# A change to a kernel

A Trainium2 kernel in raw Bass. Each change is traced through the code before it is run; then its result is given, and at the end why.

## The inputs

From the reference program:

~~~python
D_MODEL = 2048
BATCH = 1
SEQ = 256
DEPTH = 2
N_MIXERS = 2
N_A_LAYERS = (DEPTH + 1) // 2
N_B_LAYERS = DEPTH // 2
DA_HEAD_DIM = 128
DA_HEADS = D_MODEL // (2 * DA_HEAD_DIM)
SW_HEAD_DIM = 64
SW_HEADS = D_MODEL // SW_HEAD_DIM
SW_KV_HEADS = SW_HEADS // 8
SW_GROUP = SW_HEADS // SW_KV_HEADS
SW_QKV_WIDTH = (SW_HEADS + 2 * SW_KV_HEADS) * SW_HEAD_DIM
WINDOW = 128
Q_BLOCK = 128
D_FF = 4 * D_MODEL
ROPE_THETA = 10000.0
LN_EPS = 1e-5
ALPHA = (2 * DEPTH) ** 0.25
BETA = (8 * DEPTH) ** -0.25
N_MOD = 6
kernel_name = "hybrid_diffattn_swa_sink_deepnorm_adaln"
_drawn_inputs = setup_inputs
def setup_inputs(seed: int = 0) -> dict:
    key = jax.random.key(seed)
    ks = jax.random.split(key, 24)
    f32 = jnp.float32
    def nrm(k, shape, s):
        return jax.random.normal(k, shape, f32) * s
    D = D_MODEL
    return {
        "x": nrm(ks[0], (BATCH, SEQ, D), 1.0),
        "c": nrm(ks[1], (BATCH, D), 1.0),
        "w_ada": nrm(ks[2], (DEPTH, D, N_MOD * D), 0.2 * D ** -0.5),
        "b_ada": nrm(ks[3], (DEPTH, N_MOD * D), 0.02),
        "ln_mix_g": 1.0 + nrm(ks[4], (DEPTH, D), 0.02),
        "ln_mix_b": nrm(ks[5], (DEPTH, D), 0.02),
        "ln_mlp_g": 1.0 + nrm(ks[6], (DEPTH, D), 0.02),
        "ln_mlp_b": nrm(ks[7], (DEPTH, D), 0.02),
        "w_up": nrm(ks[8], (DEPTH, D, D_FF), D ** -0.5),
        "w_down": nrm(ks[9], (DEPTH, D_FF, D), BETA * D_FF ** -0.5),
        "a_w_qkv": nrm(ks[10], (N_A_LAYERS, D, 3 * D), D ** -0.5),
        "a_w_o": nrm(ks[11], (N_A_LAYERS, D, D), BETA * D ** -0.5),
        "a_lambda_q1": nrm(ks[12], (N_A_LAYERS, DA_HEAD_DIM), 0.1),
        "a_lambda_k1": nrm(ks[13], (N_A_LAYERS, DA_HEAD_DIM), 0.1),
        "a_lambda_q2": nrm(ks[14], (N_A_LAYERS, DA_HEAD_DIM), 0.1),
        "a_lambda_k2": nrm(ks[15], (N_A_LAYERS, DA_HEAD_DIM), 0.1),
        "a_subln_g": 1.0 + nrm(ks[16], (N_A_LAYERS, 2 * DA_HEAD_DIM), 0.02),
        "b_w_qkv": nrm(ks[17], (N_B_LAYERS, D, SW_QKV_WIDTH), D ** -0.5),
        "b_b_qkv": nrm(ks[18], (N_B_LAYERS, SW_QKV_WIDTH), 0.02),
        "b_sinks": nrm(ks[19], (N_B_LAYERS, SW_HEADS), 0.5),
        "b_w_o": nrm(ks[20], (N_B_LAYERS, D, D), BETA * D ** -0.5),
        "b_b_o": nrm(ks[21], (N_B_LAYERS, D), 0.02),
    }
def setup_inputs(seed=0):
    import zlib
    import numpy as np
    out = dict(_drawn_inputs(seed))
    spreads = {}
    factors = {'a_lambda_q2': 3.091,
     'a_lambda_k2': 3.1,
     'a_subln_g': 22.42,
     'b_b_qkv': 7.227,
     'b_sinks': 8.0,
     'b_b_o': 3.819}
    for name, (base, spread) in spreads.items():
        noise = np.random.default_rng([zlib.crc32(name.encode()), seed]).standard_normal(out[name].shape)
        drawn = base * np.exp(spread * noise) if base else spread * noise
        out[name] = __import__('jax').numpy.asarray(drawn.astype(out[name].dtype))
    for name, factor in factors.items():
        out[name] = (out[name] * factor).astype(out[name].dtype)
    return out
~~~

## The kernel

This version passes the check below. Parts that the changes do not touch are left out, as marked.

~~~python
import math
from contextlib import ExitStack
import numpy as np
import concourse.bass as bass
from concourse import mybir
F32 = mybir.dt.float32
F32R = mybir.dt.float32r
BF16 = mybir.dt.bfloat16
ALU = mybir.AluOpType
ACT = mybir.ActivationFunctionType
AX_X = mybir.AxisListType.X
ds = bass.ds
P = 128
D = 2048
S = 256
NT = S // P
DEPTH = 2
KT = D // P
NC = 512
NCH = D // NC
SUB = 8
SPLITS = 4
RAW = 4
DFF = 4 * D
QUARTERS = DFF // D
HA, DHA = 8, 128
HB, DHB, KVB = 32, 64, 4
THETA = 10000.0
EPS = 1e-5
ALPHA = (2 * DEPTH) ** 0.25
LAM_INIT = 0.8 - 0.6 * math.exp(-0.3 * 0)
SCALE_A = DHA ** -0.5
SCALE_B = DHB ** -0.5
# ... lines 34 to 40 stand in the diff
ADA_SLOW = ([0, 2, 4, 6], [0, 2, 4, 6], [0, 1, 2, 4, 6], [0, 2, 4])
class Count:
    def __init__(self):
        self.n = 0
    def at(self, plus=0, times=1, over=1):
        return ((self.n // over) + plus) * times
class State:
    def __init__(self):
        self.block = Count()
        self.ada = Count()
        self.t0 = Count()
        self.t1 = Count()
        self.rope = Count()
        self.up = Count()
        self.bc = [0, 0]
        self.bc_units = [0, 0]
        self.h = 0
        self.affine = 0
        self.steps = 0
def trunk(nc, x_in, c_in, w_ada, b_ada, ln_mix_g, ln_mix_b, ln_mlp_g, ln_mlp_b, w_up, w_down,
          a_w_qkv, a_w_o, a_lambda_q1, a_lambda_k1, a_lambda_q2, a_lambda_k2, a_subln_g,
          b_w_qkv, b_b_qkv, b_sinks, b_w_o, b_b_o, ident_in, mask_in, rope_a_in, rope_b_in, out):
    with ExitStack() as ctx:
# ... lines 64 to 69 left out
        def sem(name):
            return ctx.enter_context(nc.semaphore(name))
        raw = sb("raw", [P, RAW, 4, NC])
        w_hi = sb("w_hi", [P, SPLITS, 2, NC], F32R)
        w_lo = sb("w_lo", [P, SPLITS, 2, NC], F32R)
        h_hi = sb("h_hi", [P, KT, S], F32R)
        h_lo = sb("h_lo", [P, KT, S], F32R)
        f_at = place[0]
        f_hi = sb("f_hi", [P, KT, S], F32R)
        f_lo = sb("f_lo", [P, KT, S], F32R)
# ... lines 80 to 82 left out
        ada_w = sb("ada_w", [P, ADA_SLOTS, ADA_W])
        acc = sb("acc", [P, 2, ADA_W])
        gate = sb("gate", [P, D])
        bc = sb("bc", [P, 2, 2, NC])
        work = sb("work", [P, 3, NT, NC])
        ident = sb("ident", [P, P])
# ... lines 89 to 95 left out
        lnvec = sb("lnvec", [P, 4, DEPTH, KT])
        bvec = sb("bvec", [P, DEPTH * 6 * KT])
        mod = sb("mod", [P, 8 * KT])
        s1 = sb("s1", [P, KT])
        s2 = sb("s2", [P, KT])
        stats = sb("stats", [P, NT, NCH, 6])
        mv = sb("mv", [P, NT, 2])
        rstd = sb("rstd", [P, 4])
        nmr = sb("nmr", [P, NT])
# ... lines 105 to 109 left out
        R, RR, SQ = work[:, 0], work[:, 1], work[:, 2]
# ... lines 111 to 126 left out
        pair = ctx.enter_context(nc.psum_tensor("pair", [P, 2, NT, NC], F32))
        turn = ctx.enter_context(nc.psum_tensor("turn", [P, 2, 2 * NC], F32))
        T = [turn[:, 0].rearrange("p (k s) -> p k s", s=S), turn[:, 1].rearrange("p (k s) -> p k s", s=S)]
        raw_arrived = [sem(f"raw_arrived{i}") for i in range(RAW)]
        hi_ready = sem("hi_ready")
        lo_ready = sem("lo_ready")
        used = sem("used")
        evacuated = sem("evacuated")
        ada_arrived = [sem(f"ada_arrived{i}") for i in range(ADA_SLOTS)]
        ada_added = sem("ada_added")
        t_full = [sem("t0_full"), sem("t1_full")]
        t_free = [sem("t0_free"), sem("t1_free")]
        roped = sem("roped")
# ... lines 140 to 145 stand in the diff
        rstd_ready = sem("rstd_ready")
        nmr_ready = sem("nmr_ready")
        bc_arrived = [sem("bc_arrived0"), sem("bc_arrived1")]
        bc_free = [sem("bc_free0"), sem("bc_free1")]
        step = sem("step")
# ... lines 151 to 158 left out
        x_affine = sem("x_affine")
        stored = sem("stored")
# ... lines 161 to 169 left out
        den_ready = sem("den_ready")
# ... lines 171 to 176 stand in the diff
            if not (isinstance(value, int) and value <= 0):
                eng.wait_ge(s, value)
# ... lines 179 to 185 left out
        block = ctx.enter_context(nc.Block())
        @block.sync
        def _(sp):
# ... lines 189 to 266 left out
            for i in range(5):
                load_block(lambda q: w_rows(b_w_qkv[0], q * 4 * P, i * NC), ADA_EVEN if i else ADA_EVEN[4:], of)
            for j in range(NCH):
# ... lines 270 to 279 stand in the diff
            def split_hi(n):
                b = st.block
                act.wait_ge(raw_arrived[n // 2], b.at(1, 16))
                act.wait_ge(used, b.at(0, SUB) + n + 1)
                act.activation(w_hi[:, n % SPLITS], raw[:, n // 2, 2 * (n % 2):2 * (n % 2) + 2],
                               ACT.Copy).then_inc(hi_ready, 1)
            def block_done(b):
                act.wait_ge(used, (b + 1) * SUB + SPLITS)
            def block_(before=None, later=None, n0=0, n1=SUB, hooks=None):
                for n in range(n0, n1):
                    split_hi(n)
                    if before and n == 1:
                        before(st.block.at(-1), (st.block.n - 1) % 2)
                    if later and n == later[0]:
                        later[1]()
                    if hooks and n in hooks:
                        hooks[n]()
                if n1 == SUB:
                    st.block.n += 1
# ... lines 299 to 322 left out
            def v_copy(j):
                def run(b, pp):
                    block_done(b)
                    act.activation(v_a[:, :, j * NC:(j + 1) * NC], pair[:, pp], ACT.Copy).then_inc(evacuated, 1)
                return run
            def load_bc(slot, *rows):
                wait(act, bc_free[slot], st.bc[slot])
                for i, (row, n) in enumerate(rows):
                    dst = bc[:, slot].rearrange("p a n -> p (a n)")[:, NC * i:NC * i + n]
                    act.dma_start(dst, row.partition_broadcast(P)).then_inc(bc_arrived[slot], 16)
                st.bc[slot] += 1
# ... lines 334 to 369 stand in the diff
            act.activation(lam[:, 2:4], lam[:, 0:2], ACT.Exp).then_inc(silu_e, 1)
# ... lines 371 to 373 left out
            act.activation(bvec[:].rearrange("p (l k) -> p l k", l=DEPTH), turn[:, 0, 2 * P:4 * P].rearrange("p (l k) -> p l k", l=DEPTH)[:, :, 0:6 * KT],
                           ACT.Copy).then_inc(t_free[0], 1)
# ... lines 376 to 382 stand in the diff
                    block_(before=qk_copy, later=(7, turned_copy(qk_t[:, it * 16 + 4 * i:it * 16 + 4 * i + 4])))
            block_(before=v_copy(0), hooks={0: load_gate_bias(0, 2, 0)})
# ... lines 385 to 415 left out
                def hi(u):
                    j, qt = units[u]
                    act.wait_ge(slots["ot"][0], u + 1)
                    for e in range(2):
                        last = act.activation(h_hi[:, 2 * j + e, qt * P:(qt + 1) * P],
                                              turn[:, 1, NC + e * P:NC + (e + 1) * P], ACT.Copy,
                                              scale=gsub[:, e:e + 1])
                    last.then_inc(oh_ready, 1)
# ... lines 424 to 432 left out
            block_(n1=SPLITS)
            attention_a()
# ... lines 435 to 444 stand in the diff
                for it in range(QUARTERS - 1):
                    for i in range(8):
                        block_(before=up_relu if i < 4 else None, later=(4, up_square(i)) if i < 4 else None)
                for i in range(7):
# ... lines 449 to 461 stand in the diff
                return lambda: load_bc(0, (b_b_qkv[0, j * NC:(j + 1) * NC], NC))
            block_(n0=SPLITS, hooks={5: load_affine(2), 6: load_affine(3), 7: load_qkv_bias(0)})
# ... lines 464 to 473 left out
            def attention_b():
# ... lines 475 to 499 left out
                def hi(u):
                    g, qt = units[u]
                    act.wait_ge(slots["ot"][0], 2 * HA + u + 1)
                    act.activation(h_hi[:, 2 * g:2 * g + 2, qt * P:(qt + 1) * P],
                                   turn[:, 1, NC:NC + 2 * P].rearrange("p (e q) -> p e q", e=2),
                                   ACT.Copy).then_inc(oh_ready, 1)
                for i in range(len(units) + 4):
# ... lines 507 to 509 left out
                        exps(i)
# ... lines 511 to 530 stand in the diff
            def link(ins):
                st.steps += 1
                ins.then_inc(step, 1)
                dve.wait_ge(step, st.steps)
            def split_lo(n):
                dve.wait_ge(hi_ready, st.block.at(0, SUB) + n + 1)
                dve.tensor_tensor(w_lo[:, n % SPLITS], raw[:, n // 2, 2 * (n % 2):2 * (n % 2) + 2],
                                  w_hi[:, n % SPLITS].bitcast(F32), ALU.subtract).then_inc(lo_ready, 1)
# ... lines 539 to 550 left out
            def mod_out(layer, part, slot, half):
                def run():
                    dve.wait_ge(t_full[1], st.t1.at(1))
                    dve.tensor_tensor(mod[:, span(slot * KT + half * 8, 8)], turn[:, 1, 0:8],
                                      bvec[:, span(layer * 6 * KT + part * KT + half * 8, 8)],
                                      ALU.add).then_inc(t_free[1], 1)
                    st.t1.n += 1
                return run
            def gate_out(half, slot=None):
                def run():
                    sl = half if slot is None else slot
                    bc_wait(sl, 1)
                    dve.wait_ge(t_full[1], st.t1.at(1))
                    dve.scalar_tensor_tensor(gate[:, half * ADA_W:(half + 1) * ADA_W], turn[:, 1], 1.0,
                                             bc[:, sl].rearrange("p a n -> p (a n)"),
                                             ALU.add, ALU.add).then_inc(t_free[1], 1)
                    st.t1.n += 1
                    dve.wait_ge(t_free[1], st.t1.at())
                    dve.sem_inc(bc_free[sl], 1)
                return run
# ... lines 571 to 573 left out
            def block_done(b):
                dve.wait_ge(used, (b + 1) * SUB + SPLITS)
            def block_(before=None, later=None, n0=0, n1=SUB, ada=(), hooks=None):
                for n in range(n0, n1):
                    split_lo(n)
                    if before and n == 2:
                        before(st.block.at(-1), (st.block.n - 1) % 2)
                    if later and n == 4:
                        later()
                    for m in ada:
                        if m == n:
                            ada_tile()
                    if hooks and n in hooks:
                        hooks[n]()
                if n1 == SUB:
                    st.block.n += 1
            def over_t(row):
                return row.unsqueeze(1).broadcast_to([P, NT, NC])
            def cols(t, j):
                return t[:, :, j * NC:(j + 1) * NC]
# ... lines 594 to 611 left out
            def down_last(j):
                def run(b, pp):
                    down_add(j)(b, pp)
                    dve.wait_ge(evacuated, b + 3)
                    link(dve.tensor_tensor(cols(y, j), cols(y, j), over_t(gate[:, j * NC:(j + 1) * NC]), ALU.mult))
                    dve.wait_ge(x_affine, st.affine)
                    residual(j)
                return run
            def out_a(j):
                def run(b, pp):
                    block_done(b)
                    dve.tensor_tensor(cols(y, j), pair[:, pp], over_t(gate[:, j * NC:(j + 1) * NC]),
                                      ALU.mult).then_inc(evacuated, 1)
                    dve.wait_ge(evacuated, b + 3)
                    residual(j)
                return run
            def out_b(j):
                def run(b, pp):
                    block_done(b)
                    if j % 2 == 0:
                        bc_wait(j // 2, 1)
                    dve.tensor_tensor(cols(y, j), pair[:, pp], over_t(bc[:, j // 2, j % 2]),
                                      ALU.add).then_inc(evacuated, 1)
                    dve.wait_ge(evacuated, b + 3)
                    if j % 2 == 1:
                        dve.sem_inc(bc_free[j // 2], 1)
                    link(dve.tensor_tensor(cols(y, j), cols(y, j), over_t(gate[:, j * NC:(j + 1) * NC]), ALU.mult))
# ... lines 639 to 644 stand in the diff
                wait(dve, roped, st.rope.at())
                dve.tensor_tensor(R, pair[:, pp], over_t(bc[:, 0, 0]), ALU.add).then_inc(evacuated, 1)
# ... lines 647 to 673 stand in the diff
                    if j >= 2:
                        dve.wait_ge(h_ready, st.h + j - 1)
                    for i in range(4):
                        ins = dve.tensor_scalar(chunk(work[:, 1 + j % 2])[:, i], T[j % 2][:, i],
                                                s1[:, 4 * j + i:4 * j + i + 1], shift[:, 4 * j + i:4 * j + i + 1],
                                                ALU.mult, ALU.add)
# ... lines 680 to 686 stand in the diff
                u(1)
                lo(0)
                u(2)
                lo(1)
                u(3)
# ... lines 692 to 707 stand in the diff
            dve.wait_ge(loads, 16 * 9)
# ... lines 709 to 711 left out
            dve.tensor_reduce(lam[:, 0:2], prod, AX_X, ALU.add).then_inc(lam_in, 1)
# ... lines 713 to 723 left out
            dve.wait_ge(t_free[0], 1)
            st.t0.n += 1
            link(dve.tensor_scalar(gsub[:], cvec[:, 32:34], 1.0 - LAM_INIT, None, ALU.mult))
            for it in range(2):
                for half in range(2):
                    for kt in range(KT):
                        ada_tile()
# ... lines 731 to 737 stand in the diff
                    block_(ada=ADA_FAST[i % 2],
                           hooks={6: mod_out(0, it + 3, it + 2, i // 2)} if i % 2 else None)
# ... lines 740 to 788 left out
                st.h += len(units)
# ... lines 790 to 801 stand in the diff
                    for i in range(8):
                        hooks = {6: mod_out(1, it + it // 2, it + 4, i // 4)} if beside and i % 4 == 3 else None
                        block_(before=down_add(i - 4) if i >= 4 else None, later=up_lo(i) if i < 4 else None,
# ... lines 805 to 816 stand in the diff
            block_(before=qkv_bias, ada=ADA_EVEN, hooks={6: gate_out(1, 1)})
# ... lines 818 to 865 left out
            attention_b()
# ... lines 867 to 878 stand in the diff
            def link(ins):
                st.steps += 1
                ins.then_inc(pstep, 1)
                pool.wait_ge(pstep, st.steps)
# ... lines 883 to 890 stand in the diff
                flat = [t[:, :, 0:n * 2 * half].rearrange("p t (h e) -> p t h e", e=half) for t in (R, RR)]
# ... lines 892 to 896 left out
                last = pool.tensor_tensor(by[1][:, :, :, 1], by[0][:, :, :, 0], tab(1, n), ALU.mult)
# ... lines 898 to 903 left out
            for it in range(8):
                last = rotate(it + 3, it + 3, rope_a, 4, DHA // 2, None)
                last.then_inc(rope_step, 1)
                pool.wait_ge(rope_step, it + 1)
                pool.tensor_tensor(RR, RR, SQ, ALU.add).then_inc(roped, 1)
            for u in range(2 * HA):
                sm = small[:, u % 2]
                pool.wait_ge(ssq_ready, u + 1)
                wait(pool, slots["pv"][1], u - 1)
# ... lines 913 to 922 stand in the diff
                last = rotate(48 + i + 3, T0_B + i, rope_b, 8, DHB // 2, None)
                last.then_inc(rope_step, 1)
                done += 1
                pool.wait_ge(rope_step, done)
                pool.tensor_tensor(RR, RR, SQ, ALU.add).then_inc(roped, 1)
            last = rotate(52 + 3, T0_B + 4, rope_b, 4, DHB // 2, None)
            last.then_inc(rope_step, 1)
            pool.wait_ge(rope_step, done + 1)
            pool.wait_ge(y_clear, 2)
            for a in range(2):
                ins = pool.tensor_tensor(kz[:, :, :, a, a * DHB:(a + 1) * DHB],
                                         RR[:, :, 0:KVB * DHB].rearrange("p t (g e) -> p t g e", g=KVB),
# ... lines 935 to 941 stand in the diff
        def _(pe):
            st = State()
            tcount = (st.t0, st.t1)
            def turn_tile(i, src):
                wait(pe, t_free[i], tcount[i].at())
                for k in range(4):
                    for t in range(NT):
                        mm = pe.transpose(T[i][:, k, t * P:(t + 1) * P], src[:, t, k * P:(k + 1) * P], ident[:])
                mm.then_inc(t_full[i], 1)
# ... lines 951 to 961 left out
            def gate_sum():
# ... lines 963 to 968 left out
                mm.then_inc(t_full[1], 1)
                st.ada.n += KT
                st.t1.n += 1
            def turn_up():
                pe.wait_ge(evacuated, st.block.at(-1) + 3)
                turn_tile(0, R)
            def turn_roped():
# ... lines 976 to 985 stand in the diff
                    if needs and n in needs:
                        needs[n]()
                    for k in range(2):
                        kt = 2 * n + k
                        for t in range(NT):
# ... lines 991 to 993 left out
                            mm = pe.matmul(o, lo[:, kt, at], w_hi[:, n % SPLITS, k], start=False,
                                           stop=kt == KT - 1)
# ... lines 996 to 1010 stand in the diff
            pe.wait_ge(vec_in, 16 * 8)
            pe.wait_ge(silu_ready, 1)
            for i in range(4):
                mm = pe.transpose(turn[:, 0, i * P:(i + 1) * P], R[:, 0, i * P:(i + 1) * P], ident[:])
            mm.then_inc(t_full[0], 1)
            st.t0.n += 1
            pe.wait_ge(x_loaded, 16)
            pe.wait_ge(pstep, 1)
# ... lines 1019 to 1025 stand in the diff
                    hooks = {5: turn_roped}
                    if i % 2:
# ... lines 1028 to 1071 left out
            def turn_out(u, total, base):
                pe.wait_ge(slots["pv"][1], total + 1)
                pe.wait_ge(h_ready, base + u)
                for e in range(2):
                    mm = pe.transpose(turn[:, 1, NC + e * P:NC + (e + 1) * P], on_(u)[:, e * P:(e + 1) * P], ident[:])
                mm.then_inc(slots["ot"][0], 1)
            pe.wait_ge(evacuated, st.block.at(2))
            pe.wait_ge(t_free[0], st.t0.at())
            pe.wait_ge(t_free[1], st.t1.at())
            attention_a()
# ... lines 1082 to 1102 stand in the diff
                for it in range(QUARTERS - 1):
# ... lines 1104 to 1113 stand in the diff
                    hooks[4] = gate_sum
                block_(h_hi, h_lo, hooks=hooks)
            pe.wait_ge(kz_ready, 1)
            for a in range(2):
                wait(pe, t_free[0], st.t0.at())
                for k in range(4):
                    for t in range(NT):
                        mm = pe.transpose(T[0][:, k, t * P:(t + 1) * P], kz[:, t, 2 * a + k // 2, k % 2], ident[:])
                mm.then_inc(t_full[0], 1)
                st.t0.n += 1
            def attention_b():
# ... lines 1125 to 1148 left out
                def values(u):
# ... lines 1150 to 1152 left out
                    for h in range(4):
                        for k in range(qt + 1):
                            mm = pe.matmul(turn[:, 1, h * DHB:(h + 1) * DHB], et_b[u % 2][:, h, k * P:(k + 1) * P],
                                           v_b[:, k, (g // 2) * DHB:(g // 2 + 1) * DHB], start=k == 0, stop=k == qt)
                    mm.then_inc(slots["pv"][0], 1)
                for i in range(len(units) + 3):
# ... lines 1159 to 1161 left out
                        turn_e(i - 1)
# ... lines 1163 to 1169 stand in the diff
            pe.wait_ge(vb_ready, 1)
# ... lines 1171 to 1181 stand in the diff
def shape_constants():
    f = np.float32
    i = np.arange(P)
    before = np.where(i[None, :] > i[:, None], f(0), f(MASKED))
# ... lines 1186 to 1190 left out
    return dict(ident=np.eye(P, dtype=f), mask=np.concatenate([before, diagonal], 1).astype(f),
                rope_a=rope(DHA), rope_b=rope(DHB))
# ... lines 1193 to 1208 left out
~~~

## The check

Each version is built for the chip and then run in the instruction-level simulator with its race detector on. The run must end, and the outputs must be finite and agree with the reference within bounds. A version can fail by a data race, a semaphore race, a deadlock, NaN or inf, wrong values, a read of memory that it has not written, or a refusal by the build. The simulator fills memory that was never written with NaN and refuses most reads of bytes that still belong to an earlier tile.

## Change 1, to the kernel above

~~~diff
--- before.py
+++ after.py
@@ -34,7 +34,9 @@
 ADA_W = 1024
 ADA_SLOTS = 4
 MASKED = -1e30
-T0_B = 1 + 3 * 2 + 8 + 4 * QUARTERS
+T0_B = 1 + 2 + 8 + 4 * QUARTERS
+CHUNKS = [(0, 0), (0, 1), (1, 0), (1, 1), (0, 2), (1, 2), (0, 3), (1, 3)]
+HALF = 4
 MOD = {(0, "a"): 0, (0, "m"): 2, (1, "a"): 4, (1, "m"): 6}
 ADA_FAST = ([0, 1, 2, 3, 4, 5, 6, 7, 7], [0, 0, 1, 2, 2, 3, 4])
 ADA_EVEN = [0, 1, 2, 3, 5, 6, 7, 7]
@@ -140,6 +142,10 @@
         rope_step = sem("rope_step")
         f_ready = sem("f_ready")
         h_hi_ready = sem("h_hi_ready")
+        first_half = sem("first_half")
+        last_arrived = sem("last_arrived")
+        chunk_turned = sem("chunk_turned")
+        chunk_scaled = sem("chunk_scaled")
         h_ready = sem("h_ready")
         xn_ready = sem("xn_ready")
         var_ready = sem("var_ready")
@@ -171,6 +177,10 @@
         y_clear = sem("y_clear")
         kz_ready = sem("kz_ready")
         vb_ready = sem("vb_ready")
+        def bank(c):
+            return turn[:, (c % 4) // 2, (c % 2) * NC:(c % 2 + 1) * NC].rearrange("p (k s) -> p k s", s=P)
+        def scaled(c):
+            return work[:, 1 + (c % 4) // 2, c % 2].rearrange("p (k s) -> p k s", s=P)
         def chunk(tile):
             return tile.rearrange("p t n -> p (t n)").rearrange("p (k s) -> p k s", s=S)
         def wait(eng, s, value):
@@ -270,10 +280,11 @@
                 load_block(lambda q: w_rows(b_w_o[0], q * 4 * P, j * NC), ADA_EVEN if j < 3 else ADA_EVEN[:4], of)
             mlp(1)
             out_v = out.rearrange("o (t p) d -> p (o t) d", p=P)
-            for j in range(NCH):
-                sp.wait_ge(x_affine, 3 * NCH + j + 1)
-                sp.dma_start(out_v[:, :, j * NC:(j + 1) * NC], x[:, :, j * NC:(j + 1) * NC]).then_inc(stored, 16)
-            sp.wait_ge(stored, 16 * NCH)
+            for i in range(NT * NCH):
+                t, j = i // NCH, i % NCH
+                sp.wait_ge(x_affine, 3 * NCH + i + 1)
+                sp.dma_start(out_v[:, t, j * NC:(j + 1) * NC], x[:, t, j * NC:(j + 1) * NC]).then_inc(stored, 16)
+            sp.wait_ge(stored, 16 * NT * NCH)
         @block.scalar
         def _(act):
             st = State()
@@ -334,36 +345,59 @@
             def load_gate_bias(layer, part, half):
                 col = part * D + half * ADA_W
                 return lambda: load_bc(half, (b_ada[layer, col:col + ADA_W], ADA_W))
+            def load_last_rows():
+                act.wait_ge(ada_added, ADA_SLOTS + 12 * 2 * KT)
+                for j in range(NCH):
+                    for i, row in enumerate((ln_mlp_g[1], ln_mlp_b[1])):
+                        act.dma_start(ada_w[:, j, i * NC:(i + 1) * NC],
+                                      row[j * NC:(j + 1) * NC].partition_broadcast(P)).then_inc(last_arrived, 16)
             ln_rows = {}
             def load_affine(j):
                 g, b = ln_rows["now"]
                 return lambda: load_bc(j % 2, (g[j * NC:(j + 1) * NC], NC), (b[j * NC:(j + 1) * NC], NC))
-            def norm(site):
-                def xn(j):
-                    if site == 0:
-                        return
-                    for t in range(NT):
-                        act.activation(x[:, t, j * NC:(j + 1) * NC], x[:, t, j * NC:(j + 1) * NC], ACT.Identity,
-                                       bias=nmr[:, t:t + 1], scale=rstd[:, t:t + 1]).then_inc(xn_ready, 1)
+            def norm_first():
                 def hi(j):
                     t = (st.t0, st.t1)[j % 2]
                     act.wait_ge(t_free[j % 2], t.at(1))
                     t.n += 1
                     act.activation(h_hi[:, 4 * j:4 * j + 4], chunk(work[:, 1 + j % 2]),
                                    ACT.Copy).then_inc(h_hi_ready, 1)
-                if site:
-                    act.wait_ge(nmr_ready, site)
-                if site == 4:
-                    for j in range(NCH):
-                        xn(j)
-                    return
-                xn(0)
-                xn(1)
-                xn(2)
-                hi(0)
-                xn(3)
-                for j in (1, 2, 3):
+                for j in range(NCH):
                     hi(j)
+            def xn(t, j):
+                act.activation(x[:, t, j * NC:(j + 1) * NC], x[:, t, j * NC:(j + 1) * NC], ACT.Identity,
+                               bias=nmr[:, t:t + 1], scale=rstd[:, t:t + 1]).then_inc(xn_ready, 1)
+            def norm(site, base):
+                def xn_chunk(c):
+                    xn(*CHUNKS[c])
+                def scale(c):
+                    j = CHUNKS[c][1]
+                    act.wait_ge(chunk_turned, 8 * (site - 1) + c + 1)
+                    wait(act, h_ready, base + c - 3)
+                    for i in range(4):
+                        k = 4 * j + i
+                        ins = act.activation(scaled(c)[:, i], bank(c)[:, i], ACT.Identity,
+                                             bias=s2[:, k:k + 1], scale=s1[:, k:k + 1])
+                    ins.then_inc(chunk_scaled, 1)
+                split_hi(0)
+                split_hi(1)
+                act.wait_ge(nmr_ready, 2 * site - 1)
+                xn_chunk(0)
+                xn_chunk(1)
+                scale(0)
+                split_hi(2)
+                scale(1)
+                act.wait_ge(nmr_ready, 2 * site)
+                xn_chunk(2)
+                split_hi(3)
+                xn_chunk(3)
+                scale(2)
+                xn_chunk(4)
+                scale(3)
+                for c in (5, 6, 7):
+                    xn_chunk(c)
+                    scale(c - 1)
+                scale(7)
             act.wait_ge(vec_in, 16 * 8)
             act.activation(RR[0:KT, 0, 0:P], R[0:KT, 0, 0:P], ACT.Exp, scale=-1.0).then_inc(silu_e, 1)
             act.wait_ge(lam_in, 1)
@@ -376,7 +410,7 @@
             st.t0.n += 1
             st.t1.n += 4
             block_(n1=SPLITS)
-            norm(0)
+            norm_first()
             block_(n0=SPLITS)
             for it in range(2):
                 for i in range(4):
@@ -435,10 +469,8 @@
             block_(n0=SPLITS)
             for j in range(1, NCH):
                 block_()
-            def mlp(layer, site):
-                st.t1.n += (6, 2)[layer]
-                block_(n1=SPLITS)
-                norm(site)
+            def mlp(layer, site, base):
+                norm(site, base)
                 load_affine(0)()
                 load_affine(1)()
                 block_(n0=SPLITS, hooks={5: load_affine(2), 6: load_affine(3)})
@@ -449,13 +481,13 @@
                     hk = {}
                     if i in (0, 2):
                         hk = {0: load_gate_bias(layer, 5, i // 2)}
+                    if layer == 1 and i == 5:
+                        hk = {0: load_last_rows}
                     block_(before=up_relu if i < 4 else None, later=(4, up_square(i)) if i < 4 else None, hooks=hk)
             ln_rows["now"] = (ln_mix_g[0], ln_mix_b[0])
-            mlp(0, 1)
-            st.t1.n += 8
+            mlp(0, 1, 20)
             ln_rows["now"] = (ln_mlp_g[0], ln_mlp_b[0])
-            block_(n1=SPLITS)
-            norm(2)
+            norm(2, 28)
             load_affine(0)()
             load_affine(1)()
             def load_qkv_bias(j):
@@ -511,20 +543,17 @@
                     if 0 <= i - 1 < len(units):
                         turned(i - 1)
             attention_b()
-            st.t1.n += 2
             load_bc(0, (b_b_o[0, 0:2 * NC], 2 * NC))
             load_bc(1, (b_b_o[0, 2 * NC:4 * NC], 2 * NC))
             block_(n0=SPLITS)
             for j in range(1, NCH):
                 block_()
             ln_rows["now"] = (ln_mix_g[1], ln_mix_b[1])
-            mlp(1, 3)
-            ln_rows["now"] = (ln_mlp_g[1], ln_mlp_b[1])
-            load_affine(0)()
-            load_affine(1)()
-            norm(4)
-            load_affine(2)()
-            load_affine(3)()
+            mlp(1, 3, 52)
+            for t in range(NT):
+                act.wait_ge(nmr_ready, 6 + t + 1)
+                for j in range(NCH):
+                    xn(t, j)
         @block.vector
         def _(dve):
             st = State()
@@ -639,6 +668,40 @@
                     dve.wait_ge(x_affine, st.affine)
                     residual(j)
                 return run
+            J = NCH - 1
+            def known_a():
+                link(dve.tensor_scalar(cols(x, J), cols(x, J), ALPHA, None, ALU.mult))
+            def known_b():
+                link(dve.tensor_tensor(cols(y, J), over_t(bc[:, 1, 1]), over_t(gate[:, J * NC:]), ALU.mult))
+                dve.sem_inc(bc_free[1], 1)
+                dve.wait_ge(x_affine, st.affine)
+                link(dve.scalar_tensor_tensor(cols(x, J), cols(x, J), ALPHA, cols(y, J), ALU.mult, ALU.add))
+            def known_mlp():
+                dve.wait_ge(evacuated, st.block.at(-5))
+                link(dve.tensor_tensor(cols(y, J), cols(y, J), over_t(gate[:, J * NC:]), ALU.mult))
+                dve.wait_ge(x_affine, st.affine)
+                link(dve.scalar_tensor_tensor(cols(x, J), cols(x, J), ALPHA, cols(y, J), ALU.mult, ALU.add))
+            def tail(site, t):
+                b = st.block.at(-1)
+                if t == 0:
+                    dve.wait_ge(first_half, site)
+                else:
+                    block_done(b)
+                at = (slice(None), t, slice(J * NC, (J + 1) * NC))
+                ins = dve.tensor_tensor(y[at], pair[:, b % 2, t], gate[:, J * NC:], ALU.mult)
+                if t == 0:
+                    link(ins)
+                else:
+                    ins.then_inc(evacuated, 1)
+                    dve.wait_ge(evacuated, b + 3)
+                link(dve.tensor_tensor(x[at], x[at], y[at], ALU.add))
+                link(dve.bn_stats(stats[:, t, J], x[at]))
+                link(dve.bn_aggr(mv[:, t], stats[:, t].rearrange("p c s -> p (c s)")))
+                dve.tensor_scalar(rstd[:, 2 + t:3 + t], mv[:, t, 1:2], EPS, None, ALU.add).then_inc(var_ready, 1)
+            def shift_mean(site, t):
+                dve.wait_ge(rstd_ready, 2 * site - 1 + t)
+                dve.scalar_tensor_tensor(nmr[:, t:t + 1], mv[:, t, 0:1], -1.0, rstd[:, t:t + 1], ALU.mult,
+                                         ALU.mult).then_inc(nmr_ready, 1)
             def qkv_bias(b, pp):
                 block_done(b)
                 bc_wait(0, 1)
@@ -647,27 +710,9 @@
                 dve.wait_ge(evacuated, b + 3)
                 dve.sem_inc(bc_free[0], 1)
                 st.rope.n += 1
-            def norm(site, layer=0, g=0):
-                k = 2 * site
-                if site == 0:
-                    link(dve.tensor_scalar(s1[:], mod[:, KT:2 * KT], 1.0, None, ALU.add))
-                    shift = mod[:, 0:KT]
-                if 1 <= site <= 3:
-                    scale, shift0 = mod[:, (k + 1) * KT:(k + 2) * KT], mod[:, k * KT:(k + 1) * KT]
-                    link(dve.scalar_tensor_tensor(s1[:], scale, 1.0, lnvec[:, g, layer], ALU.add, ALU.mult))
-                    link(dve.scalar_tensor_tensor(s2[:], scale, 1.0, lnvec[:, g + 1, layer], ALU.add, ALU.mult))
-                    link(dve.tensor_tensor(s2[:], s2[:], shift0, ALU.add))
-                    shift = s2[:]
-                if site:
-                    for t in range(NT):
-                        ins = dve.bn_aggr(mv[:, t], stats[:, t].rearrange("p c s -> p (c s)"))
-                    link(ins)
-                    dve.tensor_scalar(rstd[:, 2:4], mv[:, :, 1], EPS, None, ALU.add).then_inc(var_ready, 1)
-                    dve.wait_ge(rstd_ready, site)
-                    dve.scalar_tensor_tensor(nmr[:], mv[:, :, 0], -1.0, rstd[:, 0:2], ALU.mult,
-                                             ALU.mult).then_inc(nmr_ready, 1)
-                if site == 4:
-                    return
+            def norm_first():
+                link(dve.tensor_scalar(s1[:], mod[:, KT:2 * KT], 1.0, None, ALU.add))
+                shift = mod[:, 0:KT]
                 def u(j):
                     t = (st.t0, st.t1)[j % 2]
                     dve.wait_ge(t_full[j % 2], t.at(1))
@@ -680,7 +725,7 @@
                     ins.then_inc(t_free[j % 2], 1)
                     t.n += 1
                 def lo(j):
-                    dve.wait_ge(h_hi_ready, 4 * site + j + 1)
+                    dve.wait_ge(h_hi_ready, j + 1)
                     dve.tensor_tensor(h_lo[:, 4 * j:4 * j + 4], chunk(work[:, 1 + j % 2]),
                                       h_hi[:, 4 * j:4 * j + 4].bitcast(F32), ALU.subtract).then_inc(h_ready, 1)
                 u(0)
@@ -692,16 +737,48 @@
                 lo(2)
                 lo(3)
                 st.h += 4
+            def coefficients(site, layer, g):
+                k = 2 * site
+                scale, shift = mod[:, (k + 1) * KT:(k + 2) * KT], mod[:, k * KT:(k + 1) * KT]
+                link(dve.scalar_tensor_tensor(s1[:], scale, 1.0, lnvec[:, g, layer], ALU.add, ALU.mult))
+                link(dve.scalar_tensor_tensor(s2[:], scale, 1.0, lnvec[:, g + 1, layer], ALU.add, ALU.mult))
+                link(dve.tensor_tensor(s2[:], s2[:], shift, ALU.add))
+            def norm(site, layer, g):
+                def split_chunk(c):
+                    t, j = CHUNKS[c]
+                    at = (slice(None), slice(4 * j, 4 * j + 4), slice(t * P, (t + 1) * P))
+                    dve.wait_ge(chunk_scaled, 8 * (site - 1) + c + 1)
+                    link(dve.tensor_copy(h_hi[at], scaled(c)))
+                    dve.tensor_tensor(h_lo[at], scaled(c), h_hi[at].bitcast(F32), ALU.subtract).then_inc(h_ready, 1)
+                coefficients(site, layer, g)
+                tail(site, 0)
+                split_lo(0)
+                shift_mean(site, 0)
+                split_lo(1)
+                tail(site, 1)
+                split_chunk(0)
+                shift_mean(site, 1)
+                split_lo(2)
+                split_chunk(1)
+                split_lo(3)
+                for c in range(2, 8):
+                    split_chunk(c)
+                st.h += 8
             def affine(site, j):
                 def run():
                     bc_wait(j % 2, 2)
-                    dve.wait_ge(xn_ready, 8 * (site - 1) + 2 * j + 2)
                     link(dve.tensor_tensor(cols(x, j), cols(x, j), over_t(bc[:, j % 2, 0]), ALU.mult))
                     dve.tensor_tensor(cols(x, j), cols(x, j), over_t(bc[:, j % 2, 1]), ALU.add).then_inc(x_affine, 1)
                     st.affine += 1
                     dve.wait_ge(x_affine, st.affine)
                     dve.sem_inc(bc_free[j % 2], 1)
                 return run
+            def affine_last(t, j):
+                at = (slice(None), t, slice(j * NC, (j + 1) * NC))
+                dve.wait_ge(last_arrived, 16 * 8)
+                dve.wait_ge(xn_ready, 8 * 3 + 4 * t + j + 1)
+                link(dve.tensor_tensor(x[at], x[at], ada_w[:, j, 0:NC], ALU.mult))
+                dve.tensor_tensor(x[at], x[at], ada_w[:, j, NC:2 * NC], ALU.add).then_inc(x_affine, 1)
             dve.sem_inc(lo_ready, SUB)
             dve.sem_inc(ada_added, ADA_SLOTS)
             dve.sem_inc(evacuated, 2)
@@ -731,7 +808,7 @@
                     mod_out(0, it, it, half)()
             dve.wait_ge(t_free[1], 4)
             block_(n1=2)
-            norm(0)
+            norm_first()
             block_(n0=2)
             for it in range(2):
                 for i in range(4):
@@ -790,12 +867,10 @@
             attention_a()
             block_(n0=3, ada=[max(n, 3) for n in ADA_FAST[1]], hooks={6: gate_out(1)})
             for j in range(1, NCH):
-                block_(before=out_a(j - 1))
-            def mlp(layer, site, g, drain_before):
-                block_(n1=3)
-                drain_before(st.block.at(-1), (st.block.n - 1) % 2)
+                block_(before=out_a(j - 1), hooks={5: known_a} if j == J else None)
+            def mlp(layer, site, g):
                 norm(site, layer, g)
-                block_(n0=3, hooks={4 + j: affine(site, j) for j in range(4)})
+                block_(n0=HALF, hooks={4 + j: affine(site, j) for j in range(4)})
                 dve.wait_ge(y_clear, (1, 3)[layer])
                 beside = layer == 0
                 for it in range(QUARTERS - 1):
@@ -805,12 +880,11 @@
                                ada=ADA_SLOW[i % 4] if beside else (), hooks=hooks)
                 for i in range(7):
                     block_(before=down_last(i - 4) if i >= 4 else None, later=up_lo(i) if i < 4 else None,
-                           ada=ADA_FAST[i % 2] if i < 4 else (), hooks={6: gate_out(i // 2)} if i in (1, 3) else None)
-            mlp(0, 1, 0, out_a(3))
-            block_(n1=3)
-            down_last(3)(st.block.at(-1), (st.block.n - 1) % 2)
+                           ada=ADA_FAST[i % 2] if i < 4 else (),
+                           hooks={6: gate_out(i // 2)} if i in (1, 3) else {5: known_mlp} if i == 6 else None)
+            mlp(0, 1, 0)
             norm(2, 0, 2)
-            block_(n0=3, ada=ADA_EVEN[4:], hooks={4 + j: affine(2, j) for j in range(4)})
+            block_(n0=HALF, ada=ADA_EVEN[4:], hooks={4 + j: affine(2, j) for j in range(4)})
             block_(before=qkv_bias, ada=ADA_EVEN)
             block_(before=qkv_bias, ada=ADA_EVEN, hooks={6: gate_out(0, 1)})
             block_(before=qkv_bias, ada=ADA_EVEN)
@@ -867,12 +941,16 @@
             block_(n0=3, ada=[max(n, 3) for n in ADA_EVEN])
             block_(before=out_b(0), ada=ADA_EVEN, hooks={6: mod_out(1, 4, 7, 0)})
             block_(before=out_b(1), ada=ADA_EVEN)
-            block_(before=out_b(2), ada=ADA_EVEN[:4], hooks={6: mod_out(1, 4, 7, 1)})
-            mlp(1, 3, 0, out_b(3))
-            down_last(3)(st.block.at(-1), (st.block.n - 1) % 2)
-            norm(4)
-            for j in range(NCH):
-                affine(4, j)()
+            block_(before=out_b(2), ada=ADA_EVEN[:4], hooks={5: known_b, 6: mod_out(1, 4, 7, 1)})
+            mlp(1, 3, 0)
+            tail(4, 0)
+            shift_mean(4, 0)
+            affine_last(0, 0)
+            tail(4, 1)
+            affine_last(0, 1)
+            shift_mean(4, 1)
+            for t, j in ((0, 2), (0, 3), (1, 0), (1, 1), (1, 2), (1, 3)):
+                affine_last(t, j)
         @block.gpsimd
         def _(pool):
             st = State()
@@ -883,8 +961,9 @@
             def power(out_, in_, s):
                 pool.tensor_tensor(out_, in_, minus_half[:, 0:in_.shape[-1]], ALU.pow).then_inc(s, 1)
             def site(i):
-                pool.wait_ge(var_ready, i)
-                power(rstd[:, 0:2], rstd[:, 2:4], rstd_ready)
+                for t in range(NT):
+                    pool.wait_ge(var_ready, 2 * i - 1 + t)
+                    power(rstd[:, t:t + 1], rstd[:, 2 + t:3 + t], rstd_ready)
             def rotate(evac, turned, table, n, half, dst):
                 wait(pool, evacuated, evac)
                 wait(pool, t_full[0], turned)
@@ -913,10 +992,10 @@
                 link(pool.tensor_scalar(sm[:, 7, 1:2], sm[:, 4, 0:1], EPS, None, ALU.add))
                 power(sm[:, 7, 0:1], sm[:, 7, 1:2], orstd_ready)
             site(1)
-            pool.wait_ge(h_ready, 24)
+            pool.wait_ge(h_ready, 28)
             pool.memset(y[:], 0.0).then_inc(y_clear, 1)
             site(2)
-            pool.wait_ge(h_ready, 28)
+            pool.wait_ge(h_ready, 36)
             pool.memset(y[:, 1], 0.0).then_inc(y_clear, 1)
             done = 8
             for i in range(4):
@@ -935,7 +1014,7 @@
                                          SQ[:, :, 0:KVB * DHB].rearrange("p t (g e) -> p t g e", g=KVB), ALU.add)
             ins.then_inc(kz_ready, 1)
             site(3)
-            pool.wait_ge(h_ready, 48)
+            pool.wait_ge(h_ready, 60)
             pool.memset(y[:], 0.0).then_inc(y_clear, 1)
             site(4)
         @block.tensor
@@ -976,10 +1055,10 @@
                 pe.wait_ge(roped, st.rope.at(1))
                 turn_tile(0, RR)
                 st.rope.n += 1
-            def block_(hi, lo, hooks=None, needs=None):
+            def block_(hi, lo, hooks=None, needs=None, n0=0, n1=SUB):
                 b = st.block
                 pp = b.n % 2
-                for n in range(SUB):
+                for n in range(n0, n1):
                     pe.wait_ge(lo_ready, b.at(0, SUB) + SUB + n + 1)
                     if n == 0:
                         pe.wait_ge(evacuated, b.at(1))
@@ -996,15 +1075,67 @@
                     mm.then_inc(used, 1)
                     if hooks and n in hooks:
                         hooks[n]()
+                if n1 == SUB:
+                    b.n += 1
+            def half_step(b, hi, lo, n, t):
+                pp = b.n % 2
+                if t == 0:
+                    pe.wait_ge(lo_ready, b.at(0, SUB) + SUB + n + 1)
+                o, at = pair[:, pp, t], slice(t * P, (t + 1) * P)
+                for k in range(2):
+                    kt = 2 * n + k
+                    pe.matmul(o, hi[:, kt, at], w_hi[:, n % SPLITS, k], start=kt == 0, stop=False)
+                    pe.matmul(o, hi[:, kt, at], w_lo[:, n % SPLITS, k], start=False, stop=False)
+                    mm = pe.matmul(o, lo[:, kt, at], w_hi[:, n % SPLITS, k], start=False, stop=kt == KT - 1)
+                if t == 1:
+                    mm.then_inc(used, 1)
+                return mm
+            def block_tail(hi, lo, hooks=None, needs=None):
+                b = st.block
+                block_(hi, lo, needs=needs, n1=HALF)
+                for n in range(HALF, SUB):
+                    mm = half_step(b, hi, lo, n, 0)
+                    if n == SUB - 1:
+                        mm.then_inc(first_half, 1)
+                    if hooks and n in hooks:
+                        hooks[n]()
+                for n in range(HALF, SUB):
+                    half_step(b, hi, lo, n, 1)
                 b.n += 1
+            def turn_chunk(site, c):
+                t, j = CHUNKS[c]
+                pe.wait_ge(xn_ready, 8 * (site - 1) + c + 1)
+                if c >= 4:
+                    pe.wait_ge(chunk_scaled, 8 * (site - 1) + c - 3)
+                for i in range(4):
+                    mm = pe.transpose(bank(c)[:, i], x[:, t, (4 * j + i) * P:(4 * j + i + 1) * P], ident[:])
+                mm.then_inc(chunk_turned, 1)
+            def block_first(site, base):
+                b = st.block
+                pe.wait_ge(t_free[0], st.t0.at())
+                pe.wait_ge(t_free[1], st.t1.at())
+                turn_chunk(site, 0)
+                turn_chunk(site, 1)
+                pe.wait_ge(evacuated, b.at(1))
+                for n in range(HALF):
+                    if n % 2 == 0:
+                        pe.wait_ge(h_ready, base + n // 2 + 1)
+                    half_step(b, h_hi, h_lo, n, 0)
+                    if n >= 2:
+                        turn_chunk(site, n)
+                for n in range(HALF):
+                    if n % 2 == 0:
+                        pe.wait_ge(h_ready, base + n // 2 + 3)
+                    half_step(b, h_hi, h_lo, n, 1)
+                    turn_chunk(site, 4 + n)
+                block_(h_hi, h_lo, n0=HALF,
+                       needs={4: lambda: pe.wait_ge(h_ready, base + 6), 6: lambda: pe.wait_ge(h_ready, base + 8)})
             def h_needs(base, per_subtile=None):
                 if per_subtile:
                     return {n: (lambda n=n: pe.wait_ge(h_ready, base + per_subtile * (n + 1))) for n in range(SUB)}
                 return {2 * j: (lambda j=j: pe.wait_ge(h_ready, base + j + 1)) for j in range(4)}
-            def norm(site):
+            def norm_first():
                 for j in range(NCH):
-                    if site:
-                        pe.wait_ge(xn_ready, 8 * (site - 1) + 2 * j + 2)
                     turn_tile(j % 2, x[:, :, j * NC:(j + 1) * NC])
             pe.sem_inc(used, SPLITS)
             pe.wait_ge(loads, 16 * 9)
@@ -1019,7 +1150,7 @@
             for it in range(2):
                 mod_sum()
                 mod_sum()
-            norm(0)
+            norm_first()
             block_(h_hi, h_lo, needs=h_needs(0))
             for it in range(2):
                 for i in range(4):
@@ -1082,21 +1213,23 @@
             for name in ("s0", "s1", "a0", "a1"):
                 pe.wait_ge(slots[name][1], HA)
             block_(h_hi, h_lo, hooks={4: gate_sum}, needs=h_needs(4, 2))
-            for j in range(1, NCH):
+            for j in range(1, NCH - 1):
                 block_(h_hi, h_lo)
+            block_tail(h_hi, h_lo)
             def f_needs():
                 pe.wait_ge(f_ready, st.up.at())
             def turn_up_count():
                 turn_up()
                 st.up.n += 1
             def mlp(layer, site, base):
-                norm(site)
-                block_(h_hi, h_lo, needs=h_needs(base))
+                block_first(site, base)
                 beside = layer == 0
-                def one(i, hooks):
+                def one(i, hooks, last=False):
                     if i < 4:
                         hooks[1] = turn_up_count
-                    if 3 <= i < 7:
+                    if last and i == 6:
+                        block_tail(f_hi, f_lo)
+                    elif 3 <= i < 7:
                         block_(f_hi, f_lo, hooks, {0: f_needs, 6: f_needs} if i == 3 else None)
                     else:
                         block_(h_hi, h_lo, hooks)
@@ -1104,10 +1237,9 @@
                     for i in range(8):
                         one(i, {4: mod_sum} if beside and i % 4 == 3 else {})
                 for i in range(7):
-                    one(i, {4: gate_sum} if i in (1, 3) else {})
+                    one(i, {4: gate_sum} if i in (1, 3) else {}, last=True)
             mlp(0, 1, 20)
-            norm(2)
-            block_(h_hi, h_lo, needs=h_needs(24))
+            block_first(2, 28)
             for i in range(4):
                 hooks = {5: turn_roped}
                 if i in (1, 3):
@@ -1163,7 +1295,7 @@
                     if 0 <= i - 2 < len(units):
                         values(i - 2)
                     if 0 <= i - 3 < len(units):
-                        turn_out(i - 3, first + i - 3, 28)
+                        turn_out(i - 3, first + i - 3, 36)
             pe.wait_ge(evacuated, st.block.at(2))
             pe.wait_ge(t_free[0], st.t0.at())
             pe.wait_ge(t_free[1], st.t1.at())
@@ -1171,11 +1303,11 @@
             attention_b()
             for name, n in (("s0", 2 * HA), ("s1", 2 * HA), ("a0", 3 * HA)):
                 pe.wait_ge(slots[name][1], n)
-            block_(h_hi, h_lo, needs=h_needs(28, 2))
+            block_(h_hi, h_lo, needs=h_needs(36, 2))
             block_(h_hi, h_lo, hooks={4: mod_sum})
             block_(h_hi, h_lo)
-            block_(h_hi, h_lo, hooks={4: mod_sum})
-            mlp(1, 3, 44)
+            block_tail(h_hi, h_lo, hooks={5: mod_sum})
+            mlp(1, 3, 52)
 _INS = ['x', 'c', 'w_ada', 'b_ada', 'ln_mix_g', 'ln_mix_b', 'ln_mlp_g', 'ln_mlp_b', 'w_up', 'w_down',
         'a_w_qkv', 'a_w_o', 'a_lambda_q1', 'a_lambda_k1', 'a_lambda_q2', 'a_lambda_k2', 'a_subln_g',
         'b_w_qkv', 'b_b_qkv', 'b_sinks', 'b_w_o', 'b_b_o']
~~~

### Trace

1. Hunks in order.
- Constants: `T0_B` loses 4; `CHUNKS` and `HALF` are new.
- Semaphores `first_half`, `last_arrived`, `chunk_turned`, `chunk_scaled`; views `bank(c)` on `turn` and `scaled(c)` on `work`.
- sync: eight output stores by token tile, gated on `x_affine`.
- scalar: `load_last_rows` into `ada_w`; `norm_first`, `xn`, and a new `norm` in chunks; t1 adjustments removed; per-tile last norm.
- vector: `known_a/b/mlp`, `tail`, `shift_mean`, `coefficients`, chunked `norm`, `affine` without its `xn_ready` wait, `affine_last`.
- gpsimd: `site` runs per tile; `h_ready` literals become 28, 36, 60.
- tensor: `half_step`, `block_tail`, `turn_chunk`, `block_first`; bases 20, 28, 36, 52; the last `mod_sum` moves to hook 5 of a `block_tail`.

2. Do the PSUM views collide? `pair[:, pp, t]` is 512 fp32, one 2 KiB bank, so tiles 0 and 1 are separate banks and the vector engine may read tile 0 while tile 1 accumulates. `bank(c)` for c = 0..3 is turn[0][0:512], turn[0][512:], turn[1][0:512], turn[1][512:], four banks. Chunk 4 reuses bank 0 after `chunk_scaled` reaches 8(site-1)+1. Groups open together lie in different banks, so one `start` does not clear another's bits. This closes.

3. Do weight slots hold? In `block_tail`, n=4..7 run tile 0 without `used`, then tile 1 with it. Slots n%4 hold all four. `split_hi(7)` needs `used` >= 8b+8, that is 8b+4 real increments above the initial 4, supplied by n=0..3. Next-block `split_hi(0)` needs n=4's tile 1. `block_first` keeps n=0..3 in the four slots the same way.

4. Can `block_first` deadlock? Tensor: turns 0, 1, then `h_ready` base+1. Scalar: `split_hi(0)`, `split_hi(1)`, `nmr_ready` 2·site-1, xn 0, xn 1, `scale(0)` after turn 0. Vector: `tail(0)`, lo 0, `shift_mean(0)`, lo 1, `tail(1)` (needs only the previous block), `split_chunk(0)`, `shift_mean(1)`, lo 2. Scalar gives hi 2 after `scale(0)`, so lo 2 is reachable. Tensor n=2 waits base+2, which is chunk 1, then turns chunk 2, whose xn follows `nmr_ready` 2·site. Tile 1 n=0 waits base+3, chunk 2=(1,0); turn 4 needs xn 5 and `chunk_scaled` 1. Last trip: turn 7 lets `scale(7)` run, then `split_chunk(7)` gives base+8, needed at n=6. No cycle appears.

5. Counts. `h_ready`: 4, +16=20, +8=28, +8=36, +16=52, +8=60; every literal agrees. `T0_B`: old 1+6+8+16=31; norms at sites 1 and 2 no longer fill t0, so 27 = 1+2+8+16. `rstd_ready` and `nmr_ready` are two per site: site 4 waits 7 and 8. `first_half` is raised four times for sites 1..4. `x_affine` 12+i+1 matches the `affine_last` order (0,0),(0,1),(0,2),(0,3),(1,0).. Each count closes.

6. `affine` lost its `xn_ready` wait. It runs after `split_chunk(7)`, which waits `chunk_scaled` 8(site-1)+8; that follows `chunk_turned`, which follows `xn_ready`. Both the scalar writes and the transposes of x are therefore behind it.

7. `scaled(c)` overwrite: c=4 waits `h_ready` base+1, raised after the subtraction that last read buffer 0. First use follows `nmr_ready`, after the vector engine's earlier work. `h_hi` is first rewritten after `tail(1)`'s `block_done`, so the output projection has finished reading it.

8. Arithmetic. `known_a` scales x by `ALPHA`, and `tail` adds pair·gate. `known_b` adds bias·gate from `bc[:, 1, 1]`, whose load was awaited in `out_b(2)`. `known_mlp` takes y after `evacuated` >= B-5: the quarter's last `down_add(3)` evacuates block B-8, and B-8+3 = B-5. All three agree with the old formula as far as printed lines show.

9. `load_last_rows` overwrites `ada_w` after `ada_added` >= 4+384; 2 layers × 6 parts × 2 halves × 16 = 384 tiles. `affine_last` waits all 128 of `last_arrived`. Closed.

10. Is everything `coefficients` reads already complete? It now runs first in `norm`, before any drain. Site 3 has k=6, so `scale` is `mod[7*KT:8*KT]`, elements 112..127. Slot 7's second half, 120..127, is written by `mod_out(1, 4, 7, 1)` in the immediately preceding block: `hooks={5: known_b, 6: mod_out(1, 4, 7, 1)}`.

11. The vector stream from there: at n=6 `dve.tensor_tensor(mod[...], turn[:, 1, 0:8], bvec..., ALU.add).then_inc(t_free[1], 1)` and no wait on `t_free[1]`. At n=7 `split_lo(7)`: `dve.wait_ge(hi_ready, ...)` and the `w_lo` subtraction. `ada=ADA_EVEN[:4]` is 0..3, so no tile follows. Then `mlp(1, 3, 0)`, `norm`, `coefficients`, whose first instruction is `scalar_tensor_tensor(s1[:], scale, 1.0, ...)`, reading elements 120..127.

12. Could the `hi_ready` wait carry the order by another engine? Scalar's `split_hi(7)` waits `raw_arrived` and `used` >= 8b+8, met by tensor steps n=0..3 of that block. The `mod_sum` that `mod_out` waits for is at hook 5, later. Scalar's block is a bare `block_()`. Nothing there depends on `mod_out` having finished.

13. Does vector program order suffice? The Trainium skill's VectorE page says the drain between ops does not make a same-engine read-after-write safe and that the compiler treats one as needing a semaphore. The same page found that one intervening op removes staleness in its measurements, and `split_lo(7)` is one such op; that measures values, and does not supply a semaphore order to a detector. The kernel treats program order as insufficient: `link` after many producers, and `dve.wait_ge(t_free[1], 4)` after the first `mod_out` calls although two `split_lo` also stand before that norm.

14. What ordered it before? Old `mlp` ran `block_(n1=3)`, then `out_b(3)` with `dve.wait_ge(evacuated, b + 3)` on its own later instruction and a `link`, all before the s1 formula. The change moved `coefficients` ahead of `tail`, so those waits now come after the read.

15. Other sites: site 1's slots 2 and 3 are written during the qkv blocks, and site 2's slots 4 and 5 during earlier quarters, with many waits between. The `mod_sum` hook itself does not deadlock: lo 5 precedes it, and `mod_out` at n=6 follows.

16. The finding is one unordered write and read of `mod` elements 120..127 on the vector engine at site 3, on every schedule as far as semaphores go. Values would probably be right because of the intervening op, and no other fault was met. The forecast is a data race, with doubt left over how strictly the detector treats a pair on one engine separated by another instruction.

Verdict before the run: it fails with a data race (chance of passing: 23 in 100).

### Result

The version failed with a data race.

~~~text
RaceCondition: Single-core race (core 0)
READ(mod_74) without proper synchronization with prior op WRITE(mod_74) which is DVE instruction #1292, but this READ is only synchronized with DVE instructions through #1290.
Prior Instruction I-7719 : DVE TensorTensor wait:S[t1_full]>=24 out=[dt.float32@mod_74_set+120:[[128, 128], [1, 8]]] in=[dt.float32@turn_set+1024:[[2048, 128], [1, 8]], dt.float32@bvec_73_set+168:[[192, 128], [1, 8]]] op=AluOpType.add  update:S[t1_free]++1
Current Instruction I-7722 : DVE TensorScalarPtr out=[dt.float32@s1_75_set:[[16, 128], [1, 16]]] in=[dt.float32@mod_74_set+112:[[128, 128], [1, 16]], 1, dt.float32@lnvec_72_set+16:[[128, 128], [1, 16]]] op0=AluOpType.add reverse0=False op1=AluOpType.mult reverse1=False apply_transpose=False is_tensor_scalar_addr=False is_scalar_tensor_tensor=True is_tensor_tensor_scan=False negate_second_output=False  update:S[step]++1
~~~

## Trying a fix

Step 10, with steps 11 to 16, found it: I-7719 is `mod_out(1, 4, 7, 1)`, writing `mod` from element 120; I-7722 is the s1 formula of `coefficients` at site 3, reading from 112. DVE is synchronized through #1290, the write is #1292. A repair can wait for its `t_free[1]` increment.

~~~diff
--- before.py
+++ after.py
@@ -739,4 +739,5 @@
                 st.h += 4
             def coefficients(site, layer, g):
+                dve.wait_ge(t_free[1], st.t1.at())
                 k = 2 * site
                 scale, shift = mod[:, (k + 1) * KT:(k + 2) * KT], mod[:, k * KT:(k + 1) * KT]
~~~

At site 3 the vector count is 24 after the last `mod_out`, so the wait covers exactly that write; sites 1 and 2 wait for 12 and 20. Every counted increment is an earlier vector instruction, as `gate_out` already assumes, so no deadlock should follow. The remaining risk is a later race that the first stop hid, in the last site's `tail` and `affine_last` or in left-out lines; passing is still the likelier outcome. Chance of passing: 77 in 100.

The patched version passed the check.

The run confirms that the added wait closes the reported pair and that nothing hidden behind it fails this check; the patched version was not run on a chip. The wait is for the write's own completion, so it cures the fault. Vector work after it is held until that `mod_out` ends. At sites 1 and 2 it adds no order, since `gate_out` already waited for the same counts; one of the increments counted at every site stands on a left-out line, and the message's `t1_full` count of 24 agrees with it.

## Why change 1 failed

The rule, from the Trainium skill's VectorE page and the message, is that program order does not make a same-engine read-after-write safe. Before the change `out_b(3)`, with its `evacuated` wait and its `link`, stood between the last `mod_out` and the s1 formula. The page measured that one intervening op removed the staleness, so a chip would likely have read right values; not run.

The trace in hindsight. Steps 10 to 14 decided it and hold. The result settles step 16's doubt: the detector does report a pair on one engine with another instruction between. The patched version's pass also clears, for the simulator, the deadlock, count and arithmetic questions that steps 2 to 9 went through; step 8 rested partly on left-out lines, as it said. Step 16's "Values would probably be right" is inference; not run.

To carry over. When a change moves a read ahead of waits on its own engine, list those waits and check whether any of them was what ordered an earlier write of the same bytes before that read; an unrelated instruction in between is no semaphore order.
